# A change to a kernel

A Trainium2 kernel in Tile. Each change is traced through the code before it is run; then its result is given, and at the end why.

## The inputs

From the reference program:

~~~python
D_MODEL = 2048
BATCH = 1
SEQ = 256
DEPTH = 2
HEAD_DIM = 128
RET_HEADS = 8
RET_W = RET_HEADS * HEAD_DIM
RET_CHUNK = 128
ROPE_BASE = 10000.0
NSA_HEADS = 8
NSA_KV_HEADS = 2
NSA_Q_W = NSA_HEADS * HEAD_DIM
NSA_KV_W = NSA_KV_HEADS * HEAD_DIM
NSA_N_BRANCH = 3
CMP_LEN = 32
CMP_STRIDE = 16
SEL_BLOCK = 64
SEL_TOPK = 16
NSA_WINDOW = 512
NSA_Q_BLOCK = 16
BAND_BLOCK = 128
CONV_W = 1024
CONV_K = 31
DIL_PATTERNS = ((128, 1), (512, 4), (2048, 16))
DIL_GROUP_HEADS = 4
DIL_HEADS = DIL_GROUP_HEADS * len(DIL_PATTERNS)
DIL_QKV_W = DIL_HEADS * HEAD_DIM
DIL_OUT_W = DIL_GROUP_HEADS * HEAD_DIM
EVEN_SPLITS = (RET_W, RET_W, RET_W, RET_W, NSA_Q_W, NSA_KV_W, NSA_KV_W, NSA_KV_W, NSA_KV_W, NSA_KV_W, NSA_KV_W, NSA_N_BRANCH * NSA_HEADS, NSA_Q_W)
EVEN_IN = sum(EVEN_SPLITS)
EVEN_MIX_W = RET_W + NSA_Q_W
ODD_SPLITS = (CONV_W, CONV_W, CONV_W, DIL_QKV_W, DIL_QKV_W, DIL_QKV_W, DIL_OUT_W)
ODD_IN = sum(ODD_SPLITS)
ODD_MIX_W = CONV_W + DIL_OUT_W
NORM_EPS = 1e-6
~~~

The reference program's inputs, by name, type and shape:

~~~text
x: float32 [1, 256, 2048]
ev_norm: float32 [1, 2048]
ev_w_in: float32 [1, 2048, 7704]
ev_w_out: float32 [1, 2048, 2048]
ev_ret_norm: float32 [1, 8, 128]
ev_nsa_q_norm: float32 [1, 128]
ev_nsa_k_norm: float32 [1, 3, 128]
ev_cmp_pos_k: float32 [1, 32, 128]
ev_cmp_pos_v: float32 [1, 32, 128]
ev_cmp_k_w1: float32 [1, 4096, 128]
ev_cmp_k_w2: float32 [1, 128, 128]
ev_cmp_v_w1: float32 [1, 4096, 128]
ev_cmp_v_w2: float32 [1, 128, 128]
od_norm: float32 [1, 2048]
od_w_in: float32 [1, 2048, 8192]
od_w_out: float32 [1, 1536, 2048]
od_dw_w: float32 [1, 31, 1024]
od_dw_b: float32 [1, 1024]
od_conv_norm_g: float32 [1, 1024]
od_conv_norm_b: float32 [1, 1024]
od_dil_q_norm: float32 [1, 128]
od_dil_k_norm: float32 [1, 128]
~~~

## The kernel

This version passes the check below.

~~~python
import math
from contextlib import ExitStack
import ml_dtypes
import numpy as np
import concourse.bacc as bacc
import concourse.bass as bass
import concourse.tile as tile
from concourse import mybir
from concourse._compat import with_exitstack
from concourse.bass_utils import run_bass_kernel_spmd
F32 = mybir.dt.float32
F32R = mybir.dt.float32r
BF16 = mybir.dt.bfloat16
AF = mybir.ActivationFunctionType
ALU = mybir.AluOpType
AX = mybir.AxisListType
PSUM = bass.MemoryType.PSUM
D = 2048
S = 256
KT = D // 128
HD = 128
SCALE = HD ** -0.5
EPS = 1e-6
NEG = -1e30
N_CMP = 15
CMP_LEN = 32
CMP_STRIDE = 16
CONV_K = 31
PAD = CONV_K - 1
DILS = (1, 4, 16)
MMB = 3
WARM = 38
HPO = 2000
EV_WIDE = [(5120, 5632), (5632, 6144), (6144, 6656), (4608, 5120),
           (0, 512), (1024, 1536), (2048, 2560), (512, 1024), (1536, 2048), (2560, 3072),
           (6680, 7192), (7192, 7704), (3072, 3584), (3584, 4096)]
EV_NARROW = (6656, 6680, 4096, 4608)
NARROW = 268
PACKS = {
    "pa": (("ident", 128), ("posk", 32), ("posv", 32), ("kng", 3), ("qng", 1), ("anyv", 2), ("w2k", 128), ("w2v", 128)),
    "pb": (("cosT", 256), ("sinT", 256), ("od_norm", 16), ("dww", 248), ("dwb", 8), ("dqg", 1), ("dkg", 1),
           ("cng", 8), ("cnb", 8)),
    "pm": (("cmpmask", 256), ("cmask", 256), ("dmsk", 768)),
}
OD_WIDE = [(1024, 1536), (0, 512), (1536, 2048), (512, 1024),
           (3072, 3584), (4608, 5120), (3584, 4096), (5120, 5632), (4096, 4608), (5632, 6144),
           (6144, 6656), (6656, 7168), (7168, 7680), (2048, 2560), (2560, 3072), (7680, 8192)]
@with_exitstack
def hybrid_kernel(ctx: ExitStack, tc: tile.TileContext, a: dict, out: bass.AP):
    nc = tc.nc
    pool = lambda name, bufs=1, **kw: ctx.enter_context(tc.tile_pool(name=name, bufs=bufs, **kw))
    const = pool("const")
    xtp = pool("xt", 4)
    wp = pool("w", 5)
    hp = pool("h", 17)
    pp = pool("probs", 2)
    sp = pool("scratch", 1)
    st = pool("stats", 2)
    ps = pool("psum", 1, space=PSUM)
    def row_bcast(src, n):
        return bass.AP(tensor=src.tensor, offset=src.offset, ap=[[0, 128], [1, n]])
    small = {}
    def load_pack(name):
        t = const.tile([128, sum(n for _, n in PACKS[name])], BF16 if name == "pm" else F32, name=name)
        nc.sync.dma_start(t, a[name])
        o = 0
        for key, n in PACKS[name]:
            small[key] = t[:, o:o + n]
            o += n
    def prep(src, n, cut=None):
        with tc.high_priority(offset=HPO):
            parts = []
            for hf in range(2):
                raw = wp.tile([128, 2, 512], F32, name="raw", tag="raw")
                wh = wp.tile([128, 2, 512], F32R, name="wh", tag="wh")
                wl = wp.tile([128, 2, 512], F32R, name="wl", tag="wl")
                if cut:
                    for k in range(2):
                        nc.sync.dma_start(raw[:, k, :n], src[:, 2 * hf + k, :])
                        cut(2 * hf + k)
                else:
                    nc.sync.dma_start(raw[:, :, :n], src[:, 2 * hf:2 * hf + 2, :])
                for k in ((0, 1), (1, 2)) if cut else ((0, 2),):
                    k = slice(*k)
                    r = raw[:, k, :n]
                    nc.scalar.copy(wh[:, k, :n], r)
                    nc.vector.tensor_sub(wl[:, k, :n], r, wh[:, k, :n].bitcast(F32))
                parts.append((wh, wl))
        return parts
    def project(src, n, lhs, evac, korder=None, lazy=None, extra=None, cut=None,
                flip=False):
        nch = src.shape[0]
        acc = [ps.tile([128, 512], F32, name=f"mm{t}", tag="mm", bufs=MMB) for t in range(2)]
        order = korder or list(range(nch))
        for i, c in enumerate(order):
            if lazy:
                lazy(c)
            parts = prep(src[c], n, cut=(lambda k: cut(c, k)) if cut and i < 3 else None)
            xh, xl = lhs[c]
            for hf in range(2):
                wh, wl = parts[hf]
                for t in range(2):
                    for j in range(2):
                        for k in range(2):
                            kk = 2 * hf + k
                            first = i == 0 and kk == 0
                            last = i == nch - 1 and kk == 3
                            if flip:
                                cs = slice((2 * t + j) * 128, (2 * t + j) * 128 + 128)
                                o = acc[t][:, j * S:j * S + S]
                                kw = dict(skip_group_check=True)
                                nc.tensor.matmul(o, wh[:, k, cs], xh[:, kk, :], start=first and j == 0, stop=False, **kw)
                                nc.tensor.matmul(o, wl[:, k, cs], xh[:, kk, :], start=False, stop=False, **kw)
                                nc.tensor.matmul(o, wh[:, k, cs], xl[:, kk, :], start=False, stop=last, **kw)
                            elif j == 0:
                                ts = slice(t * 128, t * 128 + 128)
                                o = acc[t][:, :n]
                                nc.tensor.matmul(o, xh[:, kk, ts], wh[:, k, :n], start=first, stop=False)
                                nc.tensor.matmul(o, xh[:, kk, ts], wl[:, k, :n], start=False, stop=False)
                                nc.tensor.matmul(o, xl[:, kk, ts], wh[:, k, :n], start=False, stop=last)
                        if flip == "fine" and i == nch - 1 and hf == 1:
                            with tc.high_priority(offset=HPO):
                                evac(2 * t + j, acc[t][:, j * S:j * S + S])
                    if flip != "fine" and i == nch - 1 and hf == 1:
                        with tc.high_priority(offset=HPO):
                            evac(t, acc[t])
            for f in (extra or {}).get(i, ()):
                f()
    mhalf = const.tile([128, 16], F32, name="mhalf")
    nc.gpsimd.memset(mhalf, -0.5)
    warm = const.tile([128, 16], F32, name="warm")
    with tc.high_priority(offset=2 * HPO):
        nc.scalar.activation(warm, mhalf, AF.Copy)
    nc.gpsimd.tensor_copy(mhalf, warm)
    heat = const.tile([128, 128], BF16, name="heat")
    with tc.high_priority(offset=2 * HPO):
        nc.vector.memset(heat, 0.0)
        cold = ps.tile([128, 512], F32, name="cold", tag="o")
        for i in range(WARM):
            nc.tensor.matmul(cold[:, :128], heat, heat, start=True, stop=True)
    def rsqrt(ss, n, width, name):
        ms = st.tile([128, 16], F32, name=name + "m", tag="ms")
        rs = st.tile([128, 16], F32, name=name, tag="rs", bufs=4)
        nc.gpsimd.tensor_scalar(ms[:, :n], ss, 1.0 / width, EPS, op0=ALU.mult, op1=ALU.add)
        nc.gpsimd.tensor_tensor(rs[:, :n], ms[:, :n], mhalf[:, :n], op=ALU.pow)
        return rs[:, :n]
    ones = const.tile([128, 1], F32, name="ones")
    nc.gpsimd.memset(ones, 1.0)
    evn = const.tile([128, KT], F32, name="evn")
    xT = const.tile([128, KT, S], F32, name="xT")
    sqs = [None]
    def norm_block(b, gain, first=False):
        xh = xtp.tile([128, 4, S], F32R, name="xh", tag="xh")
        xl = xtp.tile([128, 4, S], F32R, name="xl", tag="xl")
        for k in range(4):
            x, g = xT[:, 4 * b + k, :], gain[:, 4 * b + k:4 * b + k + 1]
            if first and k == 0:
                nc.vector.tensor_scalar(xh[:, k, :], x, g, None, op0=ALU.mult)
            else:
                nc.scalar.activation(xh[:, k, :], x, AF.Copy, scale=g)
            nc.vector.scalar_tensor_tensor(xl[:, k, :], x, g, xh[:, k, :].bitcast(F32),
                                           op0=ALU.mult, op1=ALU.subtract)
        return xh, xl
    def square_block(b):
        if b == 0:
            sqs[0] = hp.tile([128, S], F32, name="sqs", tag="h")
        sq = hp.tile([128, 4, S], F32, name="sqb", tag="h")
        nc.scalar.activation(sq, xT[:, 4 * b:4 * b + 4, :], AF.Square)
        nc.vector.tensor_add(sq[:, 0:2, :], sq[:, 0:2, :], sq[:, 2:4, :])
        if b == 0:
            nc.vector.tensor_add(sqs[0], sq[:, 0, :], sq[:, 1, :])
        else:
            nc.vector.tensor_add(sq[:, 0, :], sq[:, 0, :], sq[:, 1, :])
            nc.vector.tensor_add(sqs[0], sqs[0], sq[:, 0, :])
    def token_squares(tot):
        pt = ps.tile([128, 512], F32, name="tr", tag="tr", bufs=2)
        for t in range(2):
            nc.tensor.matmul(pt[:, t:t + 1], tot[:, t * 128:(t + 1) * 128], ones, start=True, stop=True)
        return pt[:, :2]
    def token_rstd(tot, name):
        ms = st.tile([128, 16], F32, name=name + "m", tag="ms")
        nc.vector.tensor_scalar(ms[:, :2], tot, 1.0 / D, EPS, op0=ALU.mult, op1=ALU.add)
        r = const.tile([128, 2], F32, name=name)
        nc.gpsimd.tensor_tensor(r, ms[:, :2], mhalf[:, :2], op=ALU.pow)
        return r
    ones128 = const.tile([128, 128], F32, name="ones128")
    nc.gpsimd.memset(ones128, 1.0)
    def token_row(r, name):
        dg = sp.tile([128, 1024], F32, name="sq", tag="sq")
        for t in range(2):
            nc.vector.tensor_scalar(dg[:, t * 128:(t + 1) * 128], ident, r[:, t:t + 1], None, op0=ALU.mult)
        pt = ps.tile([128, 512], F32, name="tr", tag="tr", bufs=2)
        nc.tensor.matmul(pt[:, :S], ones128, dg[:, :S], start=True, stop=True)
        row = const.tile([128, S], F32, name=name)
        nc.scalar.copy(row, pt[:, :S])
        return row
    lhs = []
    with tc.high_priority(offset=4 * HPO):
        nc.scalar.dma_start(evn, a["ev_norm"])
    def load_x(b, k0=0, k1=4):
        nc.sync.dma_start(xT[:, 4 * b + k0:4 * b + k1, :], a["xT"][:, 4 * b + k0:4 * b + k1, :])
    def project_both(srcs, accs, evacs):
        nch = srcs[0].shape[0]
        for c in range(nch):
            for q in range(2):
                begin = c == 0 and q == 0
                parts = prep(srcs[q][c], 512, cut=(lambda k: load_x(0, k, k + 1)) if begin else None)
                with tc.high_priority(offset=HPO):
                    if begin:
                        lhs.append(norm_block(0, evn, first=True))
                    elif q == 0:
                        lhs.append(norm_block(c, evn))
                if q == 1 and c < nch - 1:
                    load_x(c + 1)
                xh, xl = lhs[c]
                for hf in range(2):
                    wh, wl = parts[hf]
                    for t, k in [(t, k) for k in range(2) for t in range(2)] if begin else \
                            [(t, k) for t in range(2) for k in range(2)]:
                        kk = 2 * hf + k
                        last = c == nch - 1 and kk == 3
                        ts = slice(t * 128, t * 128 + 128)
                        o = accs[q][t]
                        nc.tensor.matmul(o, xh[:, kk, ts], wh[:, k, :], start=c == 0 and kk == 0, stop=False)
                        nc.tensor.matmul(o, xh[:, kk, ts], wl[:, k, :], start=False, stop=False)
                        nc.tensor.matmul(o, xl[:, kk, ts], wh[:, k, :], start=False, stop=last)
                        if last:
                            with tc.high_priority(offset=HPO):
                                evacs[q](t, o)
                if q == 0 and c < nch - 1:
                    square_block(c)
                elif c == nch - 2:
                    square_block(c + 1)
                    rstd.append(token_rstd(token_squares(sqs[0]), "rstd1"))
    def htile(name):
        return hp.tile([128, 2, 512], F32, name=name, tag="h")
    def evac_to(dst, n=512, off=0, rs=None):
        def f(t, p):
            r = rs if rs is not None else rstd[0]
            nc.scalar.activation(dst[:, t, off:off + n], p[:, :n], AF.Copy, scale=r[:, t:t + 1])
        return f
    def head_norm(view, nh, name):
        sq = sp.tile([128, 1024], F32, name="sq", tag="sq")
        sqv = sq[:, :2 * nh * 128].rearrange("p (t h d) -> p t h d", t=2, h=nh)
        nc.scalar.activation(sqv, view, AF.Square)
        ss = st.tile([128, 16], F32, name=name + "ss", tag="ss")
        nc.vector.reduce_sum(ss[:, :2 * nh], sq[:, :2 * nh * 128].rearrange("p (g d) -> p g d", d=128), axis=AX.X)
        rs = rsqrt(ss[:, :2 * nh], 2 * nh, HD, name + "rs")
        rb = rs.rearrange("p (t h) -> p t h", t=2).unsqueeze(3).to_broadcast([128, 2, nh, 128])
        nc.vector.tensor_mul(view, view, rb)
    def trans_tile():
        return ps.tile([128, 512], F32, name="tr", tag="tr", bufs=2)
    def transpose4(blocks):
        pt = trans_tile()
        for i, b in enumerate(blocks):
            nc.tensor.transpose(pt[:, i * 128:(i + 1) * 128], b, ident)
        return pt
    ew, ewn = a["ew"], a["ewn"]
    rstd = []
    hkv = htile("hkv")
    hs = [htile(f"hs{i}") for i in range(2)]
    both = ps.tile([128, 1024], F32, name="both", tag="sc")
    project_both(ew, ([ps.tile([128, 512], F32, name=f"mm{t}", tag="mm", bufs=MMB) for t in range(2)],
                      [both[:, :512], both[:, 512:]]), (evac_to(hkv), evac_to(hs[0])))
    load_pack("pa")
    load_pack("pm")
    load_pack("pb")
    ident, cmpmask, cmask = small["ident"], small["cmpmask"], small["cmask"].rearrange("p (a k) -> p a k", a=2)
    posk = small["posk"]
    posv = small["posv"]
    kng = small["kng"]
    tT = hp.tile([128, 4, S], F32, name="tT", tag="h")
    for i in range(2):
        pt = transpose4([hkv[:, t, (2 * i + g) * 128:(2 * i + g + 1) * 128] for g in range(2) for t in range(2)])
        nc.vector.tensor_copy(tT[:, 2 * i:2 * i + 2, :].rearrange("p a b -> p (a b)"), pt)
    blks = []
    for i, pos in enumerate((posk, posv)):
        blk = hp.tile([128, CMP_LEN, 2 * N_CMP], F32, name=f"blk{i}", tag="h")
        for g in range(2):
            src = tT[:, 2 * i + g, :]
            win = bass.AP(tensor=src.tensor, offset=src.offset,
                          ap=[list(src.ap[0]), [1, CMP_LEN], [CMP_STRIDE, N_CMP]])
            nc.vector.tensor_tensor(blk[:, :, g * N_CMP:(g + 1) * N_CMP], win,
                                    pos.unsqueeze(2).to_broadcast([128, CMP_LEN, N_CMP]), op=ALU.add)
        for c in range(2):
            b = hp.tile([128, 16, 64], F32R, name=f"bhl{i}{c}", tag="h")
            nc.gpsimd.memset(b.bitcast(F32), 0.0)
            v = blk[:, 16 * c:16 * c + 16, :]
            nc.scalar.copy(b[:, :, 0:30], v)
            nc.vector.tensor_sub(b[:, :, 32:62], v, b[:, :, 0:30].bitcast(F32))
            blks.append(b)
    kcT = const.tile([128, 2, 2, 16], F32R, name="kcT")
    vcmp = const.tile([128, 2, 128], F32R, name="vcmp")
    nc.gpsimd.memset(kcT.bitcast(F32), 0.0)
    hid = [None]
    def compress(i, c):
        def f():
            parts = prep(a["w1k" if i == 0 else "w1v"][c], 512)
            if c == 0:
                hid[0] = ps.tile([128, 512], F32, name="cmph", tag="o")
            b = blks[2 * i + c]
            o = hid[0][:64, :128]
            for j in range(16):
                k, cs = (j // 4) % 2, slice(128 * (j % 4), 128 * (j % 4) + 128)
                for w in parts[j // 8]:
                    nc.tensor.matmul(o, b[:, j, :], w[:, k, cs], start=(c == 0 and j == 0 and w is parts[0][0]),
                                     stop=(c == 1 and j == 15 and w is parts[1][1]))
            if c == 1:
                hidden(o, "gk" if i == 0 else "gv")
        return f
    hold = {}
    def hidden(o, name):
        lo = st.tile([32, 128], F32, name=name + "l", tag="hidl", bufs=1)
        gk = st.tile([32, 128], F32, name=name, bufs=1)
        nc.scalar.copy(lo, o[32:64, :])
        nc.vector.tensor_add(gk, o[0:32, :], lo)
        nc.scalar.activation(gk, gk, AF.Gelu_apprx_tanh)
        hold[name] = gk
    def turn(name):
        pt = trans_tile()
        nc.tensor.transpose(pt[:, :30], hold[name][:30], ident[:30, :30])
        return pt
    def k_turned():
        pt = turn("gk")
        gT = hold["gkT"] = st.tile([128, 32], F32, name="gkT", bufs=1)
        nc.vector.tensor_copy(gT[:, :30], pt[:, :30])
    def k_normed():
        pk = ps.tile([128, 1024], F32, name="cmpk", tag="sc")
        nc.tensor.matmul(pk[:30, :128], hold["gkT"][:, :30], w2k, start=True, stop=True)
        kc = hold["kc"] = st.tile([32, 128], F32, name="kc", bufs=1)
        nc.vector.tensor_copy(kc[:30], pk[:30, :128])
        scr = sp.tile([128, 1024], F32, name="sq", tag="sq")
        ss = st.tile([128, 16], F32, name="kcss", tag="ss")
        nc.scalar.activation(scr[:30, :128], kc[:30], AF.Square, accum_out=ss[:30, 0:1])
        ms = st.tile([128, 16], F32, name="kcms", tag="ms")
        rs = st.tile([128, 16], F32, name="kcrs", tag="rs", bufs=4)
        nc.gpsimd.tensor_scalar(ms[:30, :1], ss[:30, :1], 1.0 / HD, EPS, op0=ALU.mult, op1=ALU.add)
        nc.gpsimd.tensor_tensor(rs[:30, :1], ms[:30, :1], mhalf[:30, :1], op=ALU.pow)
        nc.vector.tensor_scalar(kc[:30], kc[:30], rs[:30, :1], None, op0=ALU.mult)
    def k_done():
        pt = trans_tile()
        nc.tensor.transpose(pt[:, :30], hold["kc"][:30], ident[:30, :30])
        pv = pt[:, :30].rearrange("p (g n) -> p g n", g=2)
        nc.scalar.activation(kcT[:, :, 0, :N_CMP], pv, AF.Copy, scale=kng[:, 0:1])
        nc.vector.scalar_tensor_tensor(kcT[:, :, 1, :N_CMP], pv, kng[:, 0:1], kcT[:, :, 0, :N_CMP].bitcast(F32),
                                       op0=ALU.mult, op1=ALU.subtract)
    def v_turned():
        pt = turn("gv")
        gv4 = hold["gv4"] = hp.tile([128, 2, 4, 32], F32, name="gv4", tag="h")
        nc.gpsimd.memset(gv4, 0.0)
        for g in range(2):
            nc.vector.tensor_copy(gv4[:, g, :, :N_CMP],
                                  pt[:, g * N_CMP:(g + 1) * N_CMP].unsqueeze(1).to_broadcast([128, 4, N_CMP]))
    def v_done():
        pv = ps.tile([128, 512], F32, name="cmpv", tag="o")
        for g in range(2):
            nc.tensor.matmul(pv[:, g * 128:(g + 1) * 128], hold["gv4"][:, g, :, :].rearrange("p a b -> p (a b)"), w2v,
                             start=True, stop=True)
        vf = vcmp.rearrange("p g e -> p (g e)")
        nc.scalar.copy(vf, pv[:, :256])
        nc.vector.tensor_sub(vf[32:64], pv[32:64, :256], vf[32:64].bitcast(F32))
    w2k = small["w2k"]
    w2v = small["w2v"]
    qng = small["qng"]
    anyv = small["anyv"]
    kh = hp.tile([128, 2, 512], F32R, name="kh", tag="h")
    kl = hp.tile([128, 2, 512], F32R, name="kl", tag="h")
    vh = hp.tile([128, 2, 2, 256], F32R, name="vh", tag="h")
    vl = hp.tile([128, 2, 2, 256], F32R, name="vl", tag="h")
    def split(hi, lo, src, g=None):
        if g is None:
            nc.scalar.copy(hi, src)
            nc.vector.tensor_sub(lo, src, hi.bitcast(F32))
        else:
            nc.scalar.activation(hi, src, AF.Copy, scale=g)
            nc.vector.scalar_tensor_tensor(lo, src, g, hi.bitcast(F32), op0=ALU.mult, op1=ALU.subtract)
    for br in range(2):
        h = hs[br]
        if br:
            project(ew[2], 512, lhs, evac_to(h), extra={1: [compress(0, 0)], 2: [compress(0, 1)], 3: [compress(1, 0)]})
        head_norm(h[:, :, :256].rearrange("p t (g d) -> p t g d", g=2), 2, f"kn{br}")
        split(vh[:, br], vl[:, br], h[:, :, 256:])
        for g in range(2):
            pt = trans_tile()
            for t in range(2):
                nc.tensor.transpose(pt[:, t * 128:(t + 1) * 128], h[:, t, g * 128:(g + 1) * 128], ident)
            kv = lambda x: x[:, g, :].rearrange("p (t b k) -> p t b k", t=2, b=2)[:, :, br, :]
            split(kv(kh), kv(kl), pt[:, :256].rearrange("p (t k) -> p t k", t=2), kng[:, 1 + br:2 + br])
    gates = const.tile([128, 2, 24], F32, name="gates")
    qh, ql = [], []
    for i in range(2):
        h = htile(f"nq{i}")
        if i == 0:
            def evac_gates(t, p, h=h):
                nc.scalar.activation(gates[:, t, :], p[:, :24], AF.Sigmoid, scale=rstd[0][:, t:t + 1])
                nc.scalar.activation(h[:, t, :244], p[:, 24:NARROW], AF.Copy, scale=rstd[0][:, t:t + 1])
            project(ewn[0], NARROW, lhs, evac_gates,
                    extra={0: [k_turned, compress(1, 1)], 1: [k_normed], 2: [k_done, v_turned], 3: [v_done]})
            nc.vector.tensor_mul(gates[:, :, 0:8], gates[:, :, 0:8], anyv.unsqueeze(2).to_broadcast([128, 2, 8]))
            project(ewn[1], NARROW, lhs, evac_to(h, NARROW, 244))
        else:
            project(ew[3], 512, lhs, evac_to(h))
        head_norm(h.rearrange("p t (h d) -> p t h d", d=128), 4, f"qn{i}")
        qh.append(hp.tile([128, 4, S], F32R, name=f"qh{i}", tag="h"))
        ql.append(hp.tile([128, 4, S], F32R, name=f"ql{i}", tag="h"))
        for j in range(2):
            pt = transpose4([h[:, t, (2 * j + k) * 128:(2 * j + k + 1) * 128] for k in range(2) for t in range(2)])
            hv, lv = (x[i][:, 2 * j:2 * j + 2, :].rearrange("p a b -> p (a b)") for x in (qh, ql))
            split(hv, lv, pt, qng)
    pc = ps.tile([128, 1024], F32, name="pcs", tag="sc")
    for h in range(8):
        for t in range(2):
            o = pc[:, (t * 8 + h) * 32:(t * 8 + h) * 32 + 32]
            k = kcT[:, h // 4, :, :].rearrange("p a n -> p (a n)")
            for n, q in enumerate((qh, ql)):
                nc.tensor.matmul(o, q[h // 4][:, h % 4, t * 128:(t + 1) * 128], k, start=(n == 0), stop=(n == 1))
    pcv = pc[:, :512].rearrange("p (a n) -> p a n", n=32)
    pcs = sp.tile([128, 1024], F32, name="pc", tag="sq")
    pcsv = pcs[:, :512].rearrange("p (a n) -> p a n", n=32)
    low = pcs[:, 512:768].rearrange("p (a n) -> p a n", n=16)
    nc.vector.tensor_tensor(low, pcv[:, :, 16:32], cmpmask.rearrange("p (a n) -> p a n", n=16), op=ALU.add)
    nc.gpsimd.memset(pcsv[:, :, 16:32], 0.0)
    pcw = pcsv[:, :, 0:16]
    nc.vector.tensor_tensor(pcw, pcv[:, :, 0:16], low, op=ALU.add)
    cm = st.tile([128, 16], F32, name="cm")
    nc.vector.reduce_max(cm, pcw, axis=AX.X)
    nc.vector.tensor_tensor(pcw, pcw, cm.unsqueeze(2).to_broadcast([128, 16, 16]), op=ALU.subtract)
    nc.scalar.activation(pcw, pcw, AF.Exp, scale=SCALE)
    csum = st.tile([128, 16], F32, name="csum")
    nc.vector.reduce_sum(csum, pcsv[:, :, :N_CMP], axis=AX.X)
    nc.vector.reciprocal(csum, csum)
    nc.vector.tensor_mul(csum.rearrange("p (t h) -> p t h", t=2), csum.rearrange("p (t h) -> p t h", t=2),
                         gates[:, :, 0:8])
    nc.vector.tensor_mul(pcw, pcw, csum.unsqueeze(2).to_broadcast([128, 16, 16]))
    pch = hp.tile([128, 4, 128], F32R, name="pch", tag="h")
    pcl = hp.tile([128, 4, 128], F32R, name="pcl", tag="h")
    pt = transpose4([pcs[:, i * 128:(i + 1) * 128] for i in range(4)])
    split(pch.rearrange("p a b -> p (a b)"), pcl.rearrange("p a b -> p (a b)"), pt)
    pst = [hp.tile([128, 4, 2, 128], F32R, name=f"pst{g}", tag="h") for g in range(2)]
    for h in range(8):
        g, r = h // 4, slice(32 * (h % 4), 32 * (h % 4) + 32)
        for n, src in enumerate((pch, pch, pcl)):
            v = src[r].rearrange("p (t g) k -> p t g k", t=2)[:, :, g, :]
            (nc.vector.tensor_copy if n else nc.scalar.copy)(pst[g][32 * n:32 * n + 32, h % 4], v)
    COMBOS = [(0, 0, 0), (0, 0, 1), (1, 0, 0), (1, 0, 1), (1, 1, 0), (1, 1, 1)]
    def nsa_head(h, pTh, pTl):
        g, j, e = h // 4, h % 4, h % 2
        sc = ps.tile([128, 1024], F32, name="sc", tag="sc")
        for t, o in ((1, sc[:, :512]), (0, sc[:, 512:768])):
            ts = slice(t * 128, t * 128 + 128)
            ks = slice(0, 256 * (t + 1))
            nc.tensor.matmul(o, qh[g][:, j, ts], kh[:, g, ks], start=True, stop=False)
            nc.tensor.matmul(o, qh[g][:, j, ts], kl[:, g, ks], start=False, stop=False)
            nc.tensor.matmul(o, ql[g][:, j, ts], kh[:, g, ks], start=False, stop=True)
        nm = st.tile([128, 4], F32, name="nm", bufs=3)
        p = pp.tile([128, 768], F32, name="p", tag="p")
        sm = st.tile([128, 4], F32, name="sm", bufs=3)
        cut = lambda x, b: (x[:, 512 + b * 128:640 + b * 128].unsqueeze(1),
                            x[:, :512].rearrange("p (t b k) -> p t b k", t=2, b=2)[:, :, b, :])
        for b in range(2):
            for t in range(2):
                nc.vector.tensor_tensor_reduce(out=cut(p, b)[t], in0=cut(sc, b)[t], in1=cmask[:, 1 - t:, :], scale=1.0,
                                               scalar=NEG, op0=ALU.add, op1=ALU.max,
                                               accum_out=nm[:, 2 * t + b:2 * t + b + 1])
        nc.vector.tensor_scalar(nm, nm, -SCALE, None, op0=ALU.mult)
        for b in range(2):
            for t in range(2):
                i = 2 * t + b
                nc.scalar.activation(cut(p, b)[t], cut(p, b)[t], AF.Exp, bias=nm[:, i:i + 1], scale=SCALE,
                                     accum_out=sm[:, i:i + 1])
        nc.vector.reciprocal(sm, sm)
        gv_ = gates[:, :, 8:24].rearrange("p t (b h) -> p t b h", b=2)[:, :, :, h]
        nc.vector.tensor_mul(sm.rearrange("p (t b) -> p t b", t=2), sm.rearrange("p (t b) -> p t b", t=2), gv_)
        for b in range(2):
            for t in range(2):
                nc.vector.tensor_scalar(cut(p, b)[t], cut(p, b)[t], sm[:, 2 * t + b:2 * t + b + 1], None, op0=ALU.mult)
        for c0, blocks in ((2, (0, 1, 2, 3)), (0, (4, 5))):
            pt = trans_tile()
            n = len(blocks)
            for i, b in enumerate(blocks):
                nc.tensor.transpose(pt[:, i * 128:(i + 1) * 128], p[:, b * 128:(b + 1) * 128], ident)
            split(pTh[:, c0:c0 + n, e, :], pTl[:, c0:c0 + n, e, :], pt[:, :n * 128].rearrange("p (a k) -> p a k", a=n))
    def nsa_pair(h, pTh, pTl, po):
        g = h // 4
        pov = po.rearrange("p (e s) -> p e s", e=2)
        for t in range(2):
            o = pov[:, :, t * 128:(t + 1) * 128]
            for c, (t_, k, b) in enumerate(COMBOS):
                if t_ != t:
                    continue
                ds = slice(g * 128, g * 128 + 128)
                v_h, v_l = vh[:, b, k, ds], vl[:, b, k, ds]
                kw = dict(stop=False, skip_group_check=True)
                nc.tensor.matmul(o, v_h, pTh[:, c], start=(c == 0), **kw)
                nc.tensor.matmul(o, v_h, pTl[:, c], start=False, **kw)
                nc.tensor.matmul(o, v_l, pTh[:, c], start=False, **kw)
        for e in range(2):
            nc.tensor.matmul(po[:, e * S:e * S + S], vcmp[:96, g, :],
                             pst[g][:96, h % 4 + e].rearrange("p t k -> p (t k)"),
                             start=False, stop=(e == 1), skip_group_check=True)
    no, npt = [], {}
    def nsa_piece(h):
        def f():
            if h % 4 == 0:
                no.append(hp.tile([128, 4, S], F32, name=f"no{h // 4}", tag="h"))
            if h % 2 == 0:
                for n in ("h", "l"):
                    npt[n] = pp.tile([128, 6, 2, 128], F32R, name="pT" + n, tag="pT")
            nsa_head(h, npt["h"], npt["l"])
            if h % 2:
                po = ps.tile([128, 512], F32, name="po", tag="o")
                nsa_pair(h - 1, npt["h"], npt["l"], po)
                e = h % 4
                nc.scalar.copy(no[h // 4][:, e - 1:e + 1, :].rearrange("p a b -> p (a b)"), po)
        return f
    pieces = [nsa_piece(h) for h in range(8)]
    def take(chunks):
        return {c: [pieces.pop(0)] for c in chunks if pieces}
    rrow = token_row(rstd[0], "rrow")
    cosR = small["cosT"]
    sinR = small["sinT"]
    nc.gpsimd.tensor_mul(cosR, cosR, rrow)
    nc.gpsimd.tensor_mul(sinR, sinR, rrow)
    def evac_rotary(T):
        rot = hp.tile([128, 4, S], F32, name="rot", tag="h")
        def f(b, p):
            hs = slice(2 * b, 2 * b + 2)
            pv = p.rearrange("p (h s) -> p h s", h=2)
            cb, sb = (x.unsqueeze(1).to_broadcast([128, 2, S]) for x in (cosR, sinR))
            nc.scalar.copy(rot[0:64, hs, :], pv[64:128])
            nc.scalar.copy(rot[64:128, hs, :], pv[0:64])
            nc.vector.tensor_tensor(T[:, hs, :], pv, cb, op=ALU.mult)
            nc.gpsimd.tensor_tensor(rot[:, hs, :], rot[:, hs, :], sb, op=ALU.mult)
            nc.gpsimd.tensor_add(T[:, hs, :], T[:, hs, :], rot[:, hs, :])
        return f
    ros = []
    def ret_piece(hf, h, rqT, rkT, v, dm, gr, hold):
        def f():
            sc = ps.tile([128, 1024], F32, name="rsc", tag="sc")
            nc.tensor.matmul(sc[:, :256], rkT[:, h, :128], rqT[:, h, :], start=True, stop=True)
            nc.tensor.matmul(sc[:, 256:384], rkT[:, h, 128:], rqT[:, h, 128:], start=True, stop=True)
            sT = pp.tile([128, 768], F32, name="sT", tag="p")
            nc.vector.tensor_mul(sT[:, :256], sc[:, :256], dm[:, h, :])
            nc.vector.tensor_mul(sT[:, 256:384], sc[:, 256:384], dm[:, h, :128])
            if h == 0:
                ros.append(htile(f"ro{hf}"))
            if h % 2 == 0:
                hold[0] = ps.tile([128, 512], F32, name="rpo", tag="o")
            ro, po = ros[hf], hold[0]
            hs = slice(h * 128, h * 128 + 128)
            ob = (h % 2) * 256
            nc.tensor.matmul(po[:, ob:ob + 128], sT[:, :128], v[:, 0, hs], start=True, stop=True)
            nc.tensor.matmul(po[:, ob + 128:ob + 256], sT[:, 128:256], v[:, 0, hs], start=True, stop=False)
            nc.tensor.matmul(po[:, ob + 128:ob + 256], sT[:, 256:384], v[:, 1, hs], start=False, stop=True)
            if h % 2:
                rov = ro.rearrange("p t (h e) -> p h t e", h=4)[:, h - 1:h + 1, :, :]
                nc.scalar.copy(rov, po.rearrange("p (k t e) -> p k t e", k=2, t=2))
            if h == 3:
                head_norm(ro.rearrange("p t (h d) -> p t h d", h=4), 4, f"ron{hf}")
                nc.vector.tensor_mul(ro, ro, gr.unsqueeze(1).to_broadcast([128, 2, 512]))
        return f
    for hf in range(2):
        qk = []
        for i in range(2):
            T = hp.tile([128, 4, S], F32, name=f"rT{i}_{hf}", tag="h")
            qk.append(T)
            project(ew[4 + 3 * hf + i], 512, lhs, evac_rotary(T), extra=take((1,3)), flip=True)
        v = htile(f"rv{hf}")
        project(ew[6 + 3 * hf], 512, lhs, evac_to(v), extra=take((1,3)))
        dm = hp.tile([128, 4, S], F32, name=f"dm{hf}", tag="h")
        nc.sync.dma_start(dm, a["dmask"][:, 4 * hf:4 * hf + 4, :])
        gr = hp.tile([128, 512], F32, name=f"gret{hf}", tag="h")
        nc.sync.dma_start(gr, row_bcast(a["retg"][hf * 512:hf * 512 + 512], 512))
        hold = [None]
        pieces += [ret_piece(hf, h, qk[0], qk[1], v, dm, gr, hold) for h in range(4)]
    def mix_block(src):
        xh = xtp.tile([128, 4, S], F32R, name="xh", tag="xh")
        xl = xtp.tile([128, 4, S], F32R, name="xl", tag="xl")
        for j in range(2):
            pt = transpose4([src[:, t, (2 * j + k) * 128:(2 * j + k + 1) * 128] for k in range(2) for t in range(2)])
            hv = xh[:, 2 * j:2 * j + 2, :].rearrange("p a b -> p (a b)")
            nc.scalar.copy(hv, pt)
            nc.vector.tensor_sub(xl[:, 2 * j:2 * j + 2, :].rearrange("p a b -> p (a b)"), pt, hv.bitcast(F32))
        return xh, xl
    def gated(src, dst, row):
        z = hp.tile([128, 4, S], F32, name="z", tag="h")
        xh = xtp.tile([128, 4, S], F32R, name="xh", tag="xh")
        xl = xtp.tile([128, 4, S], F32R, name="xl", tag="xl")
        def f(t, p):
            hs = slice(2 * t, 2 * t + 2)
            times_row(z[:, hs, :], p, row)
            nc.scalar.activation(z[:, hs, :], z[:, hs, :], AF.Silu)
            nc.vector.tensor_mul(z[:, hs, :], z[:, hs, :], dst[:, hs, :])
            split(xh[:, hs, :], xl[:, hs, :], z[:, hs, :])
        project(src, 512, lhs, f, extra=take(range(4)), flip=True)
        return xh, xl
    def times_row(dst, p, row):
        nc.vector.tensor_tensor(dst, p.rearrange("p (k s) -> p k s", k=2),
                                row.unsqueeze(1).to_broadcast([128, 2, S]), op=ALU.mult)
    mix = [gated(ew[10 + i], no[i], rrow) for i in range(2)]
    for i in range(2):
        z = htile(f"z{i}")
        def evac_z(t, p, z=z, o=ros[i]):
            nc.scalar.activation(z[:, t, :], p, AF.Silu, scale=rstd[0][:, t:t + 1])
            nc.vector.tensor_mul(o[:, t, :], o[:, t, :], z[:, t, :])
        project(ew[12 + i], 512, lhs, evac_z, extra=take(range(4)))
        mix.append(mix_block(ros[i]))
    lhs = mix
    odn = small["od_norm"]
    def residual(k0, k1, p):
        sl = xT[:, k0:k1, :].rearrange("p k s -> p (k s)")
        nc.vector.tensor_add(sl, p, sl)
    nxt = []
    for n in range(4):
        project(a["ewo"][n], 512, lhs, lambda t, p, n=n: residual(4 * n + 2 * t, 4 * n + 2 * t + 2, p), flip=True)
        with tc.high_priority(offset=HPO):
            nxt.append(norm_block(n, odn))
        square_block(n)
    lhs = nxt
    rstd2 = token_rstd(token_squares(sqs[0]), "rstd2")
    ow = a["ow"]
    dww = small["dww"].rearrange("p (c k) -> p c k", c=8)
    dwb = small["dwb"]
    dqg = small["dqg"]
    dkg = small["dkg"]
    dmsk = small["dmsk"].rearrange("p (a k) -> p a k", a=3)
    cng = small["cng"]
    cnb = small["cnb"]
    rrow2 = token_row(rstd2, "rrow2")
    cps = [None]
    def conv(ct, k0, k1):
        src, dst = apad[ct // 4][:, ct % 4, :], acc[ct // 4][:, ct % 4, :]
        w, b = dww[:, ct, :], dwb[:, ct:ct + 1]
        if ct % 4 < 3:
            if ct % 4 == 0 and k0 == 0:
                cps[0] = ps.tile([128, 1024], F32, name="cps", tag="sc")
            p = cps[0][:, S * (ct % 4):S * (ct % 4) + S]
            for k in range(k0, k1):
                if k == 0:
                    nc.vector.tensor_scalar(p, src[:, 0:S], w[:, 0:1], b, op0=ALU.mult, op1=ALU.add)
                else:
                    nc.vector.scalar_tensor_tensor(p, src[:, k:k + S], w[:, k:k + 1], p, op0=ALU.mult, op1=ALU.add)
            if k1 == CONV_K:
                nc.scalar.copy(dst, p)
            return
        for k in range(k0, k1):
            if k == 0:
                nc.scalar.activation(dst, src[:, 0:S], AF.Identity, scale=w[:, 0:1], bias=b)
                continue
            tap = sp.tile([128, S], F32, name="tap", tag="tap", bufs=4)
            nc.scalar.activation(tap, src[:, k:k + S], AF.Copy, scale=w[:, k:k + 1])
            nc.gpsimd.tensor_add(dst, dst, tap)
    def conv_pieces(hf):
        steps = []
        for i in range(3):
            e = [round(CONV_K * j / 16 * 3) for j in range(6)]
            e = sorted(set(min(x, CONV_K) for x in e) | {CONV_K})
            steps += [(4 * hf + i, x, y) for x, y in zip(e, e[1:])]
        def piece(i):
            def f():
                for s_ in steps[i * len(steps) // 16:(i + 1) * len(steps) // 16]:
                    conv(*s_)
                conv(4 * hf + 3, 2 * i, min(2 * i + 2, CONV_K))
            return f
        return [piece(i) for i in range(16)]
    apad, acc = [], []
    for hf in range(2):
        sg = hp.tile([128, 4, S], F32, name=f"sg{hf}", tag="h")
        au = hp.tile([128, 4, S], F32, name=f"au{hf}", tag="h")
        ap_ = pp.tile([128, 4, S + PAD], F32, name=f"apad{hf}", tag="pT")
        nc.gpsimd.memset(ap_[:, :, :PAD], 0.0)
        def evac_g(t, p, sg=sg):
            v = sg[:, 2 * t:2 * t + 2, :]
            times_row(v, p, rrow2)
            nc.scalar.activation(v, v, AF.Sigmoid)
        def evac_u(t, p, sg=sg, au=au, ap_=ap_):
            hs = slice(2 * t, 2 * t + 2)
            times_row(au[:, hs, :], p, rrow2)
            nc.gpsimd.tensor_mul(ap_[:, hs, PAD:], au[:, hs, :], sg[:, hs, :])
        project(ow[2 * hf], 512, lhs, evac_g, extra=take(range(3)), flip=True)
        project(ow[2 * hf + 1], 512, lhs, evac_u, extra=take(range(3)), flip=True)
        apad.append(ap_)
        acc.append(hp.tile([128, 4, S], F32, name=f"acc{hf}", tag="h"))
        pieces += conv_pieces(hf)
    def channel_sum(a0, a1):
        t = hp.tile([128, 4, S], F32, name="chsum", tag="h")
        nc.gpsimd.tensor_add(t, a0, a1)
        nc.gpsimd.tensor_add(t[:, 0:2, :], t[:, 0:2, :], t[:, 2:4, :])
        nc.gpsimd.tensor_add(t[:, 0, :], t[:, 0, :], t[:, 1, :])
        return t[:, 0, :]
    def conv_norm():
        tot = channel_sum(*acc)
        pt = ps.tile([128, 512], F32, name="tr", tag="tr", bufs=2)
        nc.tensor.matmul(pt[:, :S], ones128, tot, start=True, stop=True)
        mean = hp.tile([128, S], F32, name="mean", tag="h")
        nc.scalar.mul(mean, pt[:, :S], 1.0 / 1024)
        sq = []
        for c in acc:
            nc.vector.tensor_tensor(c, c, mean.unsqueeze(1).to_broadcast([128, 4, S]), op=ALU.subtract)
            q = hp.tile([128, 4, S], F32, name="csq", tag="h")
            nc.scalar.activation(q, c, AF.Square)
            sq.append(q)
        tot = channel_sum(*sq)
        pt = ps.tile([128, 512], F32, name="tr", tag="tr", bufs=2)
        for t in range(2):
            nc.tensor.matmul(pt[:, t:t + 1], tot[:, t * 128:(t + 1) * 128], ones, start=True, stop=True)
        ms = st.tile([128, 16], F32, name="lnm", tag="ms")
        nc.vector.tensor_scalar(ms[:, :2], pt[:, :2], 1.0 / 1024, EPS, op0=ALU.mult, op1=ALU.add)
        r = st.tile([128, 2], F32, name="lnr")
        nc.gpsimd.tensor_tensor(r, ms[:, :2], mhalf[:, :2], op=ALU.pow)
        row = token_row(r, "lnrow")
        for hf, c in enumerate(acc):
            nc.vector.tensor_tensor(c, c, row.unsqueeze(1).to_broadcast([128, 4, S]), op=ALU.mult)
            for k in range(4):
                ct = 4 * hf + k
                nc.scalar.activation(c[:, k, :], c[:, k, :], AF.Silu, bias=cnb[:, ct:ct + 1], scale=cng[:, ct:ct + 1])
    pieces += [conv_norm]
    dT = [[None] * 3, [None] * 3]
    for p_ in range(3):
        for i in range(2):
            h = htile(f"d{i}{p_}")
            project(ow[4 + 2 * p_ + i], 512, lhs, evac_to(h, rs=rstd2), extra=take(range(3)))
            head_norm(h.rearrange("p t (h d) -> p t h d", d=128), 4, f"dn{i}{p_}")
            T = hp.tile([128, 4, S], F32, name=f"dT{i}{p_}", tag="h")
            dT[i][p_] = T
            for j in range(2):
                pt = transpose4([h[:, t, (2 * j + k) * 128:(2 * j + k + 1) * 128] for k in range(2) for t in range(2)])
                nc.scalar.activation(T[:, 2 * j:2 * j + 2, :].rearrange("p a b -> p (a b)"), pt, AF.Copy,
                                     scale=(dqg, dkg)[i])
    dv = []
    for p_ in range(3):
        v = htile(f"dv{p_}")
        dv.append(v)
        project(ow[10 + p_], 512, lhs, evac_to(v, rs=rstd2), extra=take(range(3)))
    do = hp.tile([128, 4, S], F32, name="do", tag="h")
    def dil_unit(j, t, po, osl):
        nk = t + 1
        w = 128 * nk
        sc = ps.tile([128, 1024], F32, name="dsc", tag="sc")
        for p_ in range(3):
            o = sc[:, p_ * w:p_ * w + w]
            nc.tensor.matmul(o, dT[0][p_][:, j, t * 128:(t + 1) * 128], dT[1][p_][:, j, :w], start=True, stop=True)
        nm = st.tile([128, 4], F32, name="dnm", bufs=3)
        p = pp.tile([128, 768], F32, name="dp", tag="p")
        nc.vector.tensor_tensor_reduce(out=p[:, :3 * w].rearrange("p (a k) -> p a k", a=3),
                                       in0=sc[:, :3 * w].rearrange("p (a k) -> p a k", a=3),
                                       in1=dmsk[:, :, 256 - w:], scale=1.0, scalar=NEG, op0=ALU.add, op1=ALU.max,
                                       accum_out=nm[:, 0:1])
        nc.vector.tensor_scalar(nm[:, 1:2], nm[:, 0:1], -SCALE, None, op0=ALU.mult)
        nc.scalar.activation(p[:, :3 * w], p[:, :3 * w], AF.Exp, bias=nm[:, 1:2], scale=SCALE, accum_out=nm[:, 2:3])
        nc.vector.reciprocal(nm[:, 3:4], nm[:, 2:3])
        nc.scalar.activation(p[:, :3 * w], p[:, :3 * w], AF.Copy, scale=nm[:, 3:4])
        pT = pp.tile([128, 768], F32, name="dpT", tag="pT")
        nb = 3 * nk
        for b0 in range(0, nb, 4):
            bl = list(range(b0, min(b0 + 4, nb)))
            pt = transpose4([p[:, i * 128:(i + 1) * 128] for i in bl])
            n = 128 * len(bl)
            (nc.scalar.copy if b0 == 0 else nc.vector.tensor_copy)(pT[:, b0 * 128:b0 * 128 + n], pt[:, :n])
        for i in range(nb):
            p_, k = divmod(i, nk)
            nc.tensor.matmul(po[:, osl:osl + 128], dv[p_][:, k, j * 128:(j + 1) * 128], pT[:, i * 128:(i + 1) * 128],
                             start=(i == 0), stop=(i == nb - 1))
    dpo = [None]
    def dil_piece(j, t):
        def f():
            if t == 0:
                dpo[0] = ps.tile([128, 512], F32, name="dpo", tag="o")
            dil_unit(j, t, dpo[0], t * 128)
            if t:
                nc.scalar.copy(do[:, j, :], dpo[0][:, :S])
        return f
    while pieces:
        pieces.pop(0)()
    pieces += [dil_piece(j, t) for j in range(4) for t in range(2)]
    lhs = [gated(ow[13 + i], (acc[0], acc[1], do)[i], rrow2) for i in range(3)]
    def evac_out(n, w):
        def f(t, p):
            k = 4 * n + w * t
            residual(k, k + w, p)
            nc.sync.dma_start(out[:, k:k + w, :], xT[:, k:k + w, :])
        return f
    for n in range(4):
        project(a["owo"][n], 512, lhs, evac_out(n, 1 if n == 3 else 2), flip="fine" if n == 3 else True)
def _constants():
    f = np.float32
    c = {}
    c["ident"] = np.eye(128, dtype=f)
    q, k = np.arange(128)[:, None], np.arange(128)[None, :]
    causal = np.where(k <= q, 0.0, NEG).astype(f)
    c["cmask"] = np.stack([np.zeros_like(causal), causal], 1).astype(ml_dtypes.bfloat16)
    n = np.arange(16)
    s = np.arange(S)
    ok = (n[None, :] < N_CMP) & (n[None, :] * CMP_STRIDE + CMP_LEN - 1 <= s[:, None])
    m = np.where(ok, 0.0, NEG).astype(f).reshape(2, 128, 1, 16)
    c["cmpmask"] = np.ascontiguousarray(
        np.broadcast_to(m, (2, 128, 8, 16)).transpose(1, 0, 2, 3).reshape(128, 256)).astype(ml_dtypes.bfloat16)
    c["anyv"] = np.ascontiguousarray(ok.any(1).astype(f).reshape(2, 128).T)
    dm = np.full((128, 3, 256), NEG, f)
    for p, dil in enumerate(DILS):
        for kb in range(2):
            rel = q + 128 - (k + 128 * kb)
            good = (rel >= 0) & (rel % dil == 0) & (rel // dil <= 128)
            dm[:, p, kb * 128:(kb + 1) * 128] = np.where(good, 0.0, NEG)
    c["dmsk"] = dm.astype(ml_dtypes.bfloat16)
    half = HD // 2
    inv = np.power(f(10000.0), -np.arange(half, dtype=f) / f(half)).astype(f)
    ang = np.arange(S, dtype=f)[:, None] * inv[None, :]
    cos, sin = np.cos(ang).astype(f), np.sin(ang).astype(f)
    c["cosT"] = np.ascontiguousarray(np.concatenate([cos, cos], 1).T)
    c["sinT"] = np.ascontiguousarray(np.concatenate([-sin, sin], 1).T)
    lg = np.log(f(1.0) - f(2.0) ** (f(-5.0) - np.arange(8, dtype=f))).astype(f)
    diff = (np.arange(S)[None, :] - np.arange(128)[:, None]).astype(f)
    dmask = np.where(diff[:, None, :] >= 0, np.exp(np.maximum(diff, 0)[:, None, :] * lg[None, :, None]), 0.0)
    c["dmask"] = (dmask.astype(np.float64) * SCALE).astype(f)
    return c
def kernel(**inp):
    i = {k: np.asarray(v) for k, v in inp.items()}
    A = np.ascontiguousarray
    def groups(w, cols):
        kt = w.shape[0] // 512
        w4 = w.reshape(kt, 4, 128, w.shape[1])
        return A(np.stack([w4[:, :, :, lo:hi].transpose(0, 2, 1, 3) for lo, hi in cols]))
    full = [(n * 512, n * 512 + 512) for n in range(4)]
    x = i["x"][0]
    arr = dict(_constants())
    arr["xT"] = A(x.T.reshape(KT, 128, S).transpose(1, 0, 2))
    arr["ev_norm"] = A(i["ev_norm"][0].reshape(KT, 128).T)
    arr["od_norm"] = A(i["od_norm"][0].reshape(KT, 128).T)
    arr["ew"] = groups(i["ev_w_in"][0], EV_WIDE)
    g0, g1, q0, q1 = EV_NARROW
    ewi = i["ev_w_in"][0]
    arr["ewn"] = groups(np.concatenate([ewi[:, g0:g1], ewi[:, q0:q1]], 1), [(0, NARROW), (NARROW, 2 * NARROW)])
    ewo = i["ev_w_out"][0]
    arr["ewo"] = groups(np.concatenate([ewo[1024:], ewo[:1024]]), full)
    arr["ow"] = groups(i["od_w_in"][0], OD_WIDE)
    owo = i["od_w_out"][0]
    arr["owo"] = groups(owo, full)
    arr["posk"] = A(i["ev_cmp_pos_k"][0].T)
    arr["posv"] = A(i["ev_cmp_pos_v"][0].T)
    for n in ("k", "v"):
        arr["w1" + n] = A(i[f"ev_cmp_{n}_w1"][0].reshape(2, 16, 128, 128).transpose(0, 2, 1, 3)).reshape(2, 128, 4, 512)
        arr["w2" + n] = A(i[f"ev_cmp_{n}_w2"][0])
    arr["kng"] = A(i["ev_nsa_k_norm"][0].T)
    arr["qng"] = A(i["ev_nsa_q_norm"][0][:, None])
    arr["retg"] = A(i["ev_ret_norm"][0].reshape(-1))
    arr["dww"] = A(i["od_dw_w"][0].reshape(CONV_K, 8, 128).transpose(2, 1, 0))
    arr["dwb"] = A(i["od_dw_b"][0].reshape(8, 128).T)
    arr["cng"] = A(i["od_conv_norm_g"][0].reshape(8, 128).T)
    arr["cnb"] = A(i["od_conv_norm_b"][0].reshape(8, 128).T)
    arr["dqg"] = A(i["od_dil_q_norm"][0][:, None])
    arr["dkg"] = A(i["od_dil_k_norm"][0][:, None])
    for name, parts in PACKS.items():
        arr[name] = A(np.concatenate([arr.pop(key).reshape(128, n) for key, n in parts], 1))
    nc = bacc.Bacc("TRN2", target_bir_lowering=False, num_devices=1, dynamic_dma_scratch_size=1024)
    arrays, aps = {}, {}
    for name, v in arr.items():
        arrays[f"in_{name}"] = v
        aps[name] = nc.dram_tensor(f"in_{name}", v.shape, mybir.dt.from_np(v.dtype), kind="ExternalInput").ap()
    out = nc.dram_tensor("out_0", (128, KT, S), F32, kind="ExternalOutput").ap()
    with tile.TileContext(nc, schedule_with_timeline_sim=True) as tc:
        hybrid_kernel(tc, aps, out)
    r = run_bass_kernel_spmd(nc, [arrays], core_ids=[0])
    return A(r.results[0]["out_0"].transpose(2, 1, 0).reshape(1, S, D))
~~~

## The check

Each version is built for the chip and then run in the instruction-level simulator with its race detector on. The run must end, and the outputs must be finite and agree with the reference within bounds. A version can fail by a data race, a semaphore race, a deadlock, NaN or inf, wrong values, a read of memory that it has not written, or a refusal by the build. The simulator fills memory that was never written with NaN and refuses most reads of bytes that still belong to an earlier tile. Tile gives a tile its slot at its first write; tiles of one tag take their slots in the order in which the code first writes them, while other ready work may be reordered; a deadlock over slots is found when the kernel is built.

## Change 1, to the kernel above

~~~diff
--- before.py
+++ after.py
@@ -67,7 +67,7 @@
         for key, n in PACKS[name]:
             small[key] = t[:, o:o + n]
             o += n
-    def prep(src, n, cut=None):
+    def prep(src, n, cut=None, half=None):
         with tc.high_priority(offset=HPO):
             parts = []
             for hf in range(2):
@@ -80,6 +80,8 @@
                         cut(2 * hf + k)
                 else:
                     nc.sync.dma_start(raw[:, :, :n], src[:, 2 * hf:2 * hf + 2, :])
+                    if half:
+                        half(hf)
                 for k in ((0, 1), (1, 2)) if cut else ((0, 2),):
                     k = slice(*k)
                     r = raw[:, k, :n]
@@ -204,16 +206,19 @@
         for c in range(nch):
             for q in range(2):
                 begin = c == 0 and q == 0
-                parts = prep(srcs[q][c], 512, cut=(lambda k: load_x(0, k, k + 1)) if begin else None)
+                parts = prep(srcs[q][c], 512, cut=(lambda k: load_x(0, k, k + 1)) if begin else None,
+                             half=(lambda hf: load_x(c, 2 * hf, 2 * hf + 2)) if c and q == 0 else None)
                 with tc.high_priority(offset=HPO):
                     if begin:
                         lhs.append(norm_block(0, evn, first=True))
                     elif q == 0:
                         lhs.append(norm_block(c, evn))
-                if q == 1 and c < nch - 1:
-                    load_x(c + 1)
+                if q == 0 and c == nch - 1:
+                    square_block(c)
                 xh, xl = lhs[c]
                 for hf in range(2):
+                    if q == 0 and c == nch - 1 and hf == 1:
+                        rstd.append(token_rstd(token_squares(sqs[0]), "rstd1"))
                     wh, wl = parts[hf]
                     for t, k in [(t, k) for k in range(2) for t in range(2)] if begin else \
                             [(t, k) for t in range(2) for k in range(2)]:
@@ -229,9 +234,6 @@
                                 evacs[q](t, o)
                 if q == 0 and c < nch - 1:
                     square_block(c)
-                elif c == nch - 2:
-                    square_block(c + 1)
-                    rstd.append(token_rstd(token_squares(sqs[0]), "rstd1"))
     def htile(name):
         return hp.tile([128, 2, 512], F32, name=name, tag="h")
     def evac_to(dst, n=512, off=0, rs=None):
~~~

### Trace

**Step 1. The diff, hunk by hunk.**
- Hunk 1: `prep` gains a parameter `half=None`. No buffer is touched.
- Hunk 2: in the branch without `cut`, after each DMA of a `raw` half, `half(hf)` is called if given. It touches whatever the callback writes.
- Hunk 3: `project_both` passes `half=(lambda hf: load_x(c, 2 * hf, 2 * hf + 2)) if c and q == 0 else None`, which writes `xT`. The old `load_x(c + 1)` at q == 1 goes. `square_block(c)` for c == 3 now sits before that chunk's matmuls (tag "h", `sqs`). `token_rstd(token_squares(sqs[0]), "rstd1")` sits between hf 0 and hf 1 of c == 3, q == 0 (PSUM tag "tr", stats tag "ms", const `rstd1`).
- Hunk 4: the `elif c == nch - 2` branch, holding `square_block(c + 1)` and the old `rstd.append`, goes.

**Step 2. Is every block of `xT` written before it is read?** `nch` is 4, since D is 2048 and each chunk holds 512 rows.
- c=0, q=0: `cut` is set, so `load_x(0, k, k + 1)` runs for k = 0..3 and writes rows 0..3. `c and q == 0` is falsy, so `half` is None. `norm_block(0)` follows.
- c=0, q=1: no x load. Nothing here reads block 1; the matmuls use `lhs[0]`.
- c=1, q=0: `prep` issues raw half 0, then `load_x(1, 0, 2)` for `xT[:, 4:6, :]`, then raw half 1 and `load_x(1, 2, 4)` for `xT[:, 6:8, :]`. `norm_block(1, evn)` comes after `prep` returns.
- c=3, q=0: rows 12:14 and 14:16, then `norm_block(3)`, then `square_block(3)`.

All 16 rows are written once, before their first reader in the traced code. The DMA-to-engine waits come from the overlap of these slices with `x = xT[:, 4 * b + k, :]`, which the framework tracks.

**Step 3. Does the lambda catch a stale `c`?** It is called inside the same `prep` call, while `c` still has the iteration's value. Its `hf` is a parameter filled by `half(hf)`. The first lambda, for `cut`, is unchanged. No late binding arises.

**Step 4. Are the new DMAs legal and in bounds?** Both sides are [128, 2, 256] fp32, with 128 partitions outermost and a contiguous run of 512 elements per partition. The descriptors are few, far from the 65,535 per engine limit. Two in-flight DMAs on the sync queue have no completion order, but their destinations are disjoint from each other and from `raw`, so no order is needed between them.

**Step 5. Does the sum of squares still hold all four blocks exactly once?** The line `if q == 0 and c < nch - 1: square_block(c)` gives b = 0, 1, 2. The new `if q == 0 and c == nch - 1: square_block(c)` gives b = 3. `sqs[0]` is created at b == 0 and receives an add at b = 1, 2, 3. Then `token_squares` runs once. The sum order is unchanged, 0+1+2+3, so the values match the former ones.

**Step 6. Is `rstd[0]` present when an evacuation asks for it?** `evac_to` reads `rstd[0]` at call time. The first call is at q=0, c=3, `last` true: kk = 2·1 + 1 = 3, so hf = 1. The append stands at the head of hf == 1, before the t, k loop. `begin` is false, so the order is t=0: k=0,1; t=1: k=0,1, and the first evacuation comes after two trips. The list exists: `rstd = []` is executed before the call. The q=1 evacuations come later. The activation's `scale=r[:, t:t+1]` follows the GpSimd `pow` in traced order, so it waits across engines.

The evacuation is traced at high priority while its producers are not. Does that let it overtake them? Priority picks only among ready work; the recorded dependence on `rstd1` keeps it back.

**Step 7. Do the inserted matmuls damage open accumulation groups?** At that point acc q=0 (two "mm" banks) and `both` (two banks, tag "sc") hold partial sums. `token_squares` takes a "tr" tile, a separate bank: 3 mm + 2 tr + 1 o + 2 sc = 8 banks. The Trainium skill's page on PSUM says `first_mm` clears bits only over the bank it writes, by quadrant. So `start=True` on `pt[:, t:t + 1]` leaves the open sums alone. Within `pt`, the second start clears bits of the bank, not the data of column 0, and neither column accumulates further. No collision arises on those open groups: VectorE reads `pt`, whose bank no other PE write shares at that time.

**Step 8. Can the slots deadlock?** TensorE now reaches `token_squares` before hf 1 of chunk 3. Its chain is x DMA, the Square on ScalarE, VectorE adds, and finally PE. None of these needs a result of the hf 1 matmuls or of the later q=1 weights.
- Tag "h", 17 slots: first writes are sqb0, sqs, sqb1, sqb2, sqb3, hkv, hs0, seven in all, so nothing waits for a release here.
- Tags "xh" and "xl", 4 slots each: four norm blocks take exactly four, as they must; later users come after `project_both`.
- "raw", "wh", "wl", 5 slots each, two per `prep`: the tile that needs a sixth slot waits for readers that stand earlier in the code. For example, the fourth `prep` waits on the matmuls of the first ones, before any c=3 work.
- "tr": the first use of the tag, two slots. "ms": first use, two slots.
- "mm": q=0 accumulators are released by evacuations that depend only on `rstd1` and their own matmuls.

Every wait inside `project_both` points backward in program order; no cycle exists there.

**Step 9. Neighbours of the removed block.** The old placement gave `square_block(3)` a position before chunk 3. Among the waits that went with it were x DMA to ScalarE and VectorE to PE; both are regenerated at the new place, like the others. `ones` and `mhalf` are written by GpSimd before `project_both`, so the moved matmul and `pow` read written bytes. `rstd1` is still allocated once, 8 bytes per partition. The later `token_row(rstd[0], "rrow")` gets the same tile. The later reuse of `sqs[0]`, in `square_block(0)` of the output loop, allocates a new tile.

**Step 10. Operand legality.** `token_rstd` reads PSUM with VectorE and gives GpSimd only the SBUF `ms`, so the moved code keeps GpSimd off PSUM. The matmul with `ones` is fp32 on both sides. No dtype or view is new apart from the two-row slices of `xT`.

**Step 11. Weighing.** Nothing found leads to a failure. The riskiest new access is the evacuation's read of `rstd[0]` within the same q=0, c=3 trip, closed by the append at `hf == 1` ahead of the `last` matmul. The second is `norm_block(c)` reading rows loaded in the same trip, closed by `half(hf)` running inside `prep` first. The change should affect timing only, and the forecast is a pass.

Verdict before the run: it passes the check (chance of passing: 94 in 100).

### Result

The version passed the check.

## Why change 1 passed

A near version read memory that it had not written, or went out of bounds:

~~~text
RuntimeError: Attempt to read data for sbuf tensor xT_128 (id: 11) accessed memory that's uninitialized
~~~

From that version to this one:

~~~diff
--- before.py
+++ after.py
@@ -214,6 +214,10 @@
                     elif q == 0:
                         lhs.append(norm_block(c, evn))
+                if q == 0 and c == nch - 1:
+                    square_block(c)
                 xh, xl = lhs[c]
                 for hf in range(2):
+                    if q == 0 and c == nch - 1 and hf == 1:
+                        rstd.append(token_rstd(token_squares(sqs[0]), "rstd1"))
                     wh, wl = parts[hf]
                     for t, k in [(t, k) for k in range(2) for t in range(2)] if begin else \
@@ -231,7 +235,4 @@
                 if q == 0 and c < nch - 1:
                     square_block(c)
-                elif c == nch - 2:
-                    square_block(c + 1)
-                    rstd.append(token_rstd(token_squares(sqs[0]), "rstd1"))
     def htile(name):
         return hp.tile([128, 2, 512], F32, name=name, tag="h")
~~~

The rule comes from the code, and the near version's message confirms it: a row of `xT` must be loaded in traced order before an instruction reads it.

This change makes block 3 arrive late. `half` calls `load_x(c, 2 * hf, 2 * hf + 2)` inside `prep`, and only at q == 0 of trip c. Rows 12 to 15 are therefore written in trip c = 3, where the original `load_x(c + 1)` had written them at c = 2, q = 1.

The place most easily broken is `square_block`, which reads `xT[:, 4 * b:4 * b + 4, :]`. The line that keeps it right is `if q == 0 and c == nch - 1:` with `square_block(c)`, which stands after `prep` and `norm_block(c, evn)`.

The near version still had `elif c == nch - 2:` with `square_block(c + 1)`. At c = 2, q = 1 that squares block 3, which no DMA has yet filled, so `xT_128` was read uninitialized. In the original kernel, `load_x(c + 1)` earlier in that same trip protected this read.

The sum then reaches `rstd1` at `hf == 1`, before the `last` matmul whose evacuation reads `rstd[0]`.

On a chip. No chip run of this version is shown, and a pass in the simulator leaves that open.

The trace in hindsight. The forecast was right. Step 2 decided it: it lists rows 12:14 and 14:16, then `norm_block(3)`, then `square_block(3)`, which is exactly the order the near version lacks. Step 6 closes the other risk, since the append at `hf == 1` precedes the kk = 3 matmul and its evacuation. 

The pass settles the slot doubt of step 8 for this build, and the order of summation and the late `rstd1` of steps 5 and 6 in the simulator. Step 11 ranks the `rstd[0]` read and `norm_block(c)` as the riskiest accesses; the near version's run shows that `square_block` of block 3 is just as exposed.

To carry over. When a change moves a load to a later loop trip, list every reader of that block, including those that index ahead with `c + 1`, and check that each one is traced after the new load.
